# A change to a kernel

A Trainium2 kernel in raw Bass. Each change is traced through the code before it is run; then its result is given, and at the end why.

## The inputs

From the reference program:

~~~python
D_MODEL = 1024
BATCH = 1
SEQ = 1024
DEPTH = 1
MEM_LEN = 256
EXPAND = 2
D_MIX = EXPAND * D_MODEL
GLA_HEADS = 4
GLA_HEAD_K = 128
GLA_HEAD_V = 256
GLA_KEY_WIDTH = GLA_HEADS * GLA_HEAD_K
GLA_VAL_WIDTH = GLA_HEADS * GLA_HEAD_V
GLA_LOWRANK = 16
GLA_GATE_TAU = 16.0
HGRN_HEADS = 4
HGRN_HEAD_DIM = 128
HGRN_WIDTH = HGRN_HEADS * HGRN_HEAD_DIM
LB_FLOOR = 1e-30
XATTN_HEADS = 4
XATTN_HEAD_DIM = 128
XATTN_WIDTH = XATTN_HEADS * XATTN_HEAD_DIM
SPLIT_SIZES = (GLA_KEY_WIDTH, GLA_KEY_WIDTH, GLA_VAL_WIDTH, GLA_LOWRANK,
               HGRN_WIDTH, HGRN_WIDTH, HGRN_WIDTH,
               XATTN_WIDTH,
               D_MIX)
D_IN_PROJ = 6160
CHUNK = 16
NORM_EPS = 1e-6
PLE_DIM = 256
CHUNK_2 = 128
A_GROUPS = 8
A_GROUP_DIM = D_MODEL // A_GROUPS
A_WIDTH = A_GROUPS * A_GROUP_DIM
B_HEADS = 8
B_QK_DIM = 64
B_V_DIM = 2 * B_QK_DIM
B_QK_WIDTH = B_HEADS * 2 * B_QK_DIM
B_WIDTH = B_HEADS * B_V_DIM
Q_BLOCK = 128
ROPE_THETA = 10000.0
LN_EPS = 1e-5
RMS_EPS = 1e-5
def setup_inputs(seed=0):
    out = dict(first_inputs(seed))
    for name, value in second_inputs(seed + 1).items():
        if name != "x":
            out[name + "_2"] = value
    return out
def setup_inputs(seed=0):
    import zlib
    import numpy as np
    out = dict(_drawn_inputs(seed))
    spreads = {}
    factors = {'gla_b_gate': 3.449,
     'a_ln_g_2': 35.718,
     'a_ln_b_2': 64.0,
     'a_b_s_2': 8.0,
     'b_lam_q1_2': 3.693,
     'b_lam_k1_2': 8.0,
     'b_lam_q2_2': 64.0,
     'b_lam_k2_2': 64.0,
     'b_subln_g_2': 8.0}
    for name, (base, spread) in spreads.items():
        noise = np.random.default_rng([zlib.crc32(name.encode()), seed]).standard_normal(out[name].shape)
        drawn = base * np.exp(spread * noise) if base else spread * noise
        out[name] = __import__('jax').numpy.asarray(drawn.astype(out[name].dtype))
    for name, factor in factors.items():
        out[name] = (out[name] * factor).astype(out[name].dtype)
    return out
~~~

## The kernel

This version passes the check below. Parts that the changes do not touch are left out, as marked.

~~~python
from contextlib import ExitStack
import concourse.bass as bass
import concourse.mybir as mybir
import numpy as np
F32 = mybir.dt.float32
F32R = mybir.dt.float32r
I32 = mybir.dt.int32
ACT = mybir.ActivationFunctionType
ALU = mybir.AluOpType
AX = mybir.AxisListType
P = 128
TOK = 1024
D = 1024
KT = D // P
NT = TOK // P
HALF = 512
CB = 256
SLOTS = 4
# ... lines 19 to 24 left out
HEADS = 4
LEVELS = 7
CH = HALF // P
B_HEADS = 8
# ... lines 29 to 35 left out
Q1, K1, HQ, HF, XQ, GATE = 0, 512, 1024, 1536, 2048, 2560
ROWS1 = GATE + 2 * D
UA, ZA, ZB, GA, GB = 0, 1024, 2048, 3072, 4096
ROWS2 = GB + D
VA, QH, KH, VH, PG = 0, D, 2 * D, 3 * D, 4 * D
NORM, MEMN, GLAB, HLB, GLAN, HGN, XAN, SUBG, E1, E2, ROOT = 0, 8, 16, 20, 24, 26, 27, 28, 29, 30, 31
def build(nc, I, out):
    def dram(name, shape):
        return nc.dram_tensor(name, shape, F32, kind="Internal").ap()
    feat1 = dram("feat1", [ROWS1, TOK])
    tok1 = dram("tok1", [TOK, 1536])
# ... lines 47 to 50 left out
    feat2 = dram("feat2", [ROWS2, TOK])
    tok2 = dram("tok2", [TOK, 5 * D])
    ybT = dram("ybT", [D, TOK])
    prodA = dram("prodA", [D, TOK])
    prodB = dram("prodB", [D, TOK])
    ctx = ExitStack()
    with ctx:
# ... lines 58 to 61 left out
        ident = sb("ident", [P, P])
# ... lines 63 to 68 left out
        small = sb("small", [P, 64])
        at_hi = sb("at_hi", [P, KT, TOK], F32R)
        at_lo = sb("at_lo", [P, KT, TOK], F32R)
        w_raw = sb("w_raw", [P, 2, KT, CB])
        w_hi = [sb(f"w_hi{b}", [P, KT, CB], F32R) for b in range(2)]
        w_lo = [sb(f"w_lo{b}", [P, KT, CB], F32R) for b in range(2)]
# ... lines 75 to 111 left out
            X = sb("X", [P, NT, D], F32, own)
# ... lines 113 to 131 left out
        with ExitStack() as own:
            dq = sb("da_q", [P, NT, 2, 2, 32], F32, own)
            dk = sb("da_k", [P, NT, 2, 2, 32], F32, own)
            dtq = sb("da_tq", [P, 4, NT, 2, 32], F32, own)
            dtk = sb("da_tk", [P, 4, NT, 2, 32], F32, own)
            dqT = sb("da_qT", [P, TOK], F32, own)
            dkT = sb("da_kT", [P, TOK], F32, own)
            dv = sb("da_v", [P, NT, P], F32, own)
            dp = sb("da_p", [P, 2, TOK], F32, own)
            da = sb("da_a", [P, TOK], F32, own)
            daT = sb("da_aT", [P, NT, P], F32, own)
            dg = sb("da_gate", [P, TOK], F32, own)
            dy = sb("da_y", [P, TOK], F32, own)
            don = sb("da_on", [P, 2, P], F32, own)
            djunk = sb("da_junk", [P, P], F32, own)
# ... lines 147 to 156 left out
        ps_a = bank(2, 2)
        ps_b = bank(4, 2)
        ps_6, ps_7 = bank(6)[:, 0, :], bank(7)[:, 0, :]
# ... lines 160 to 165 left out
        def give_credits(eng, engine):
            for s, credit in credits.get(engine, []):
                eng.sem_inc(s, credit)
        w_loaded = [sem("w_loaded0"), sem("w_loaded1")]
        w_high = sem("w_high")
        w_split = credited("w_split", "pool", 2)
        tile_done = credited("tile_done", "pe", 8)
        tile_out = credited("tile_out", "act", 2)
        stored = [credited(f"stored{n}", "act", 16) for n in range(SLOTS)]
# ... lines 175 to 185 left out
        def phase_end(eng, n):
            eng.drain().then_inc(phase, 1)
            eng.wait_ge(phase, 5 * n)
        def root(pool, to, of, eps, sem_, between):
            shape = list(of.shape)
            pool.tensor_tensor(to, of, cols[:, eps:eps + 1].broadcast_to(shape), ALU.add).then_inc(sem_, 1)
            pool.wait_ge(sem_, between)
# ... lines 193 to 301 stand in the diff
                with act.Fori(0, s.n // 2) as it:
                    for b in range(2):
# ... lines 304 to 326 stand in the diff
        scaled, mem_tp, mem_ev, mem_prod, mem_out = (
            sem(n) for n in ("scaled", "mem_tp", "mem_ev", "mem_prod", "mem_out"))
        def p0_sp(sp):
            sp.dma_start(mem_in[:], I["mem"].rearrange("(t p) d -> p t d", p=P)).then_inc(mem_ld, 16)
            for to, of in ((ident, "ident"), (cols, "cols"), (causal, "causal"), (w_up, "w_up")):
                sp.dma_start(to[:], I[of]).then_inc(consts_in, 16)
            for n in range(2):
                sp.dma_start(w_mem[:, n, :, :].rearrange("p k n -> p (k n)"),
# ... lines 335 to 341 stand in the diff
                             I["w_mem"][(n + 2) * P:(n + 3) * P, :]).then_inc(memw_ld[n], 16)
        def p0_act(act):
            junk = stage[:].rearrange("p (a b) n -> p a (b n)", a=2)
            for t in range(MT + NT):
# ... lines 346 to 348 left out
                nc.scalar.activation(junk[:, t % 2], mem_in[:, t, :] if t < MT else x0[:, t - MT, :], ACT.Square,
                                     scale=D ** -0.5, accum_out=small[:, t:t + 1]).then_inc(ss_done, 1)
            act.wait_ge(consts_in, 64)
            for k in range(KT):
                act.wait_ge(mem_tp, k + 1)
                nc.scalar.activation(mem_t[:, k, :], ps_fill[k % 4][:, 0:MEM], ACT.Copy,
                                     scale=cols[:, MEMN + k:MEMN + k + 1]).then_inc(mem_ev, 1)
            for n in range(2 * KT):
                act.wait_ge(fill_tp, n + 1)
                nc.scalar.activation(at_hi[:, n % KT, n // KT * HALF:(n // KT + 1) * HALF], ps_fill[n % 4], ACT.Copy,
                                     scale=cols[:, NORM + n % KT:NORM + n % KT + 1]).then_inc(fill_hi, 1)
            for b in range(2):
                act.wait_ge(w_loaded[b], 16)
                nc.scalar.activation(w_hi[b][:], w_raw[:, b, :, :], ACT.Copy).then_inc(w_high, 1)
        def p0_dve(dve):
# ... lines 364 to 368 left out
            for n in range(8):
                dve.wait_ge(mem_prod, n + 1)
                if n < 4:
                    to, of = mkT[:, n, :], ps_6 if n % 2 == 0 else ps_7
                else:
                    blk, t = (n - 4) // 2, n % 2
                    to, of = mv[:, t, blk * CB:(blk + 1) * CB], ps_6 if n % 2 == 0 else ps_7
# ... lines 376 to 382 left out
        def p0_pe(pe):
# ... lines 384 to 393 left out
            for n in range(8):
                blk = n // 2
# ... lines 396 to 861 left out
        def fill_high(act, loads):
            for k in range(KT):
                act.wait_ge(fill_in[k % 2], 16 * ((loads + k) // 2 + 1))
                nc.scalar.activation(at_hi[:, k, :], fill[:, k % 2, :], ACT.Copy).then_inc(fill_hi, 1)
# ... lines 866 to 870 left out
        def p4_sp(sp):
            sp.dma_start(X[:], I["x"].rearrange("(t p) d -> p t d", p=P)).then_inc(x_in, 16)
# ... lines 873 to 875 left out
            all_products(sp, gemm_out[0])
            fill_load(sp, mixT[D:2 * D, :], FILLED1, KT)
            gemm_sp(sp, gemm_out[1])
            for t in range(NT):
                sp.wait_ge(n_scaled, t + 1)
                sp.dma_start(x2_dram[t * P:(t + 1) * P, :], X[:, t, :]).then_inc(x2_st, 16)
            sp.wait_ge(x2_st, 16 * NT)
        def p4_act(act):
            fill_high(act, 0)
            gemm_act(act, gemm_out[0])
# ... lines 886 to 892 stand in the diff
                nc.scalar.activation(xj[:], X[:, t, :], ACT.Square, scale=D ** -0.5,
                                     accum_out=small[:, t:t + 1]).then_inc(n_ss, 1)
            for n in range(2 * KT):
                act.wait_ge(fill_tp, 2 * KT + n + 1)
                nc.scalar.activation(at_hi[:, n % KT, n // KT * HALF:(n // KT + 1) * HALF], ps_fill[n % 4],
                                     ACT.Copy).then_inc(fill_hi, 1)
        def p4_dve(dve):
            fill_low(dve, FILLED0)
            dve.wait_ge(x_in, 16)
            gemm_dve_add(dve, gemm_out[0])
# ... lines 903 to 911 left out
            for n in range(2 * KT):
                k, h = n % KT, n // KT
                dve.wait_ge(fill_hi, FILLED2 + n + 1)
                part = slice(h * HALF, (h + 1) * HALF)
# ... lines 916 to 932 left out
        def p7_sp(sp):
# ... lines 934 to 938 left out
            with sp.Fori(0, NT) as it:
                row = sp.snap(it * P)
# ... lines 941 to 994 left out
        d_const, d_in, d_in_v = sem("d_const"), sem("d_in"), sem("d_in_v")
        d_tab, d_taba = sem("d_tab"), sem("d_taba")
        d_rq = sem("d_rq")
        d_rk = sem("d_rk")
        d_tq, d_tk = sem("d_tq"), sem("d_tk")
        d_eq = credited("d_eq", "act", 1)
        d_ek = credited("d_ek", "dve", 1)
# ... lines 1002 to 1004 left out
        d_e = credited("d_e", "act", 2)
        d_a = credited("d_a", "dve", 1)
        d_at = credited("d_at", "pe", 1)
        d_ate = credited("d_ate", "act", 1)
        d_o = credited("d_o", "pe", 1)
        d_ss, d_rs = sem("d_ss"), sem("d_rs")
        d_on = credited("d_on", "dve", 1)
        d_F = credited("d_F", "pe", 2)
        d_y = credited("d_y", "dve", 1)
        d_st = credited("d_st", "act", 16)
        DSCALE = DK ** -0.5
        AT_GROUPS = sum((qb + 4) // 4 for qb in range(NT))
        def p8_sp(sp):
# ... lines 1018 to 1034 stand in the diff
            for n, (a, b) in enumerate(((x1, c), (x2, s), (x2, c), (x1, s))):
                eng.tensor_tensor(tmp[:, n], a, b, ALU.mult).then_inc(done, 1)
            eng.wait_ge(done, it * 6 + 4)
            eng.tensor_tensor(x1, tmp[:, 0], tmp[:, 1], ALU.subtract).then_inc(done, 1)
# ... lines 1039 to 1050 stand in the diff
            turns = dang[:, 1]
            link(dve, nc.vector.tensor_tensor(dang[:, 0], dpos[:].rearrange("p (t o) -> p t o", o=1).broadcast_to([P, NT, 32]),
                                              dfr[:].broadcast_to([P, NT, 32]), ALU.mult))
            for n in range(2):
                shift = 0.25 if n == 0 else 0.0
                to = dcs[:, n, :, 0, :]
                link(dve, nc.vector.tensor_scalar(turns, dang[:, 0], 1 / (2 * np.pi), shift, ALU.mult, ALU.add))
                link(dve, nc.vector.tensor_scalar(turns, turns, ROUND, None, ALU.add))
                link(dve, nc.vector.tensor_scalar(turns, turns, ROUND, None, ALU.subtract))
                link(dve, nc.vector.scalar_tensor_tensor(to, turns, -TWO_PI_HI, dang[:, 0], ALU.mult, ALU.add))
# ... lines 1061 to 1066 left out
            nc.vector.tensor_reduce(dlam[:, 0:2], dlv[:, 0:4:2, :], AX.X, ALU.add).then_inc(d_tab, 1)
# ... lines 1068 to 1071 left out
            with dve.Fori(0, B_HEADS) as it:
                dve.wait_ge(d_in, it * 32 + 32)
                rope(dve, dq, dtq, d_rq, it)
                dve.wait_ge(d_tk, it + 1)
                nc.vector.tensor_copy(dkT[:], ps_b[:].rearrange("p a n -> p (a n)")).then_inc(d_ek, 1)
                scores_max(dve, it, 0)
                for qb in range(NT):
                    n = (qb + 1) * P
                    dve.wait_ge(d_e, it * 16 + (2 * qb + 4))
                    nc.vector.reciprocal(small[:, 8:10], small[:, 4:6]).then_inc(d_x, 1)
# ... lines 1082 to 1086 left out
                    dve.wait_ge(d_at, it * AT_GROUPS + (sum((q + 4) // 4 for q in range(qb)) + 1))
                    nc.vector.scalar_tensor_tensor(da[:, 0:n], dp[:, 0, 0:n], small[:, 8:9], dp[:, 1, 0:n], ALU.mult,
                                                   ALU.add).then_inc(d_a, 1)
                    if qb < NT - 1:
                        scores_max(dve, it, qb + 1)
                    dve.wait_ge(d_rs, it * 16 + (2 * qb + 2))
                    dve.wait_ge(d_F, it * 8 + (qb + 1))
                    nc.vector.tensor_scalar(don[:, qb % 2, :], ps_7[:, 0:P], small[:, 13:14], None, ALU.mult).then_inc(d_on, 1)
                    if qb == 0:
                        dve.wait_ge(d_in_v, it * 32 + 32)
                        dve.wait_ge(d_st, it * 16 + 16)
                    dve.wait_ge(d_F, it * 8 + (qb + 3))
                    tok = slice(qb * P, (qb + 1) * P)
                    nc.vector.scalar_tensor_tensor(dy[:, tok], ps_7[:, P:2 * P], dlam[:, 6:7], dg[:, tok], ALU.mult,
                                                   ALU.mult).then_inc(d_y, 1)
        def scores_max(dve, it, qb):
            for m, ps in enumerate((ps_a, ps_b)):
# ... lines 1104 to 1109 left out
                nc.vector.reduce_max(small[:, m:m + 1], flat[:, 0:(qb + 1) * P], AX.X).then_inc(d_x, 1)
                dve.wait_ge(d_x, x + 2)
                nc.vector.tensor_scalar(small[:, 2 + m:3 + m], small[:, m:m + 1], -DSCALE, None, ALU.mult).then_inc(d_nm, 1)
        def p8_act(act):
            act.wait_ge(d_tab, 1)
            for n in range(2):
# ... lines 1116 to 1144 stand in the diff
            for m, ps in enumerate((ps_a, ps_b)):
                act.wait_ge(d_nm, it * 16 + (2 * qb + m + 1))
                n = (qb + 1) * P
                nc.scalar.activation(dp[:, m, 0:n], ps[:].rearrange("p a n -> p (a n)")[:, 0:n], ACT.Exp,
# ... lines 1149 to 1188 stand in the diff
                pe.wait_ge(d_e, it * 16 + (2 * qb + m + 1))
                rows = slice(m * DK, (m + 1) * DK)
                for a in range(0, n, HALF):
                    w = min(HALF, n - a)
                    last = nc.tensor.matmul(ps[:, a // HALF, 0:w], dqT[rows, qb * P:(qb + 1) * P], dkT[rows, a:a + w],
                                            start=True, stop=True)
                last.then_inc(d_s, 1)
# ... lines 1196 to 1198 left out
        def p9_sp(sp):
# ... lines 1200 to 1209 left out
            sp.dma_start(X[:], x2_dram.rearrange("(t p) d -> p t d", p=P)).then_inc(x_in, 16)
# ... lines 1211 to 1238 left out
        def p9_act(act):
# ... lines 1240 to 1242 left out
            for k in range(KT):
                act.wait_ge(m_sum, 2 * k + 2)
                nc.scalar.activation(at_hi[:, k, :], fill[:, k % 2, :], ACT.Copy).then_inc(fill_hi, 1)
            gemm_act(act, gemm_last)
        def p9_dve(dve):
# ... lines 1248 to 1261 left out
            for t in range(NT):
                dve.wait_ge(p_prod, t + 1)
                dve.wait_ge(pg_in, 16 * (t + 1))
                link(dve, nc.vector.tensor_tensor(fill[:, t % 2, :], ps_a[:].rearrange("p a n -> p (a n)"),
                                                  fill[:, t % 2, :], ALU.mult))
                nc.vector.scalar_tensor_tensor(X[:, t, :], X[:, t, :], ALPHA, fill[:, t % 2, :], ALU.mult,
                                               ALU.add).then_inc(p_out, 1)
# ... lines 1269 to 1275 stand in the diff
                    last = nc.vector.bn_stats(st[:, 6 * n:6 * n + 6], X[:, t, n * HALF:(n + 1) * HALF])
                link(dve, last)
                nc.vector.bn_aggr(small[:, 0:2], st).then_inc(n_var, 1)
                dve.wait_ge(n_root, 2 * t + 2)
                link(dve, nc.vector.tensor_scalar(X[:, t, :], X[:, t, :], small[:, 0:1], small[:, 2:3], ALU.subtract, ALU.mult))
                link(dve, nc.vector.tensor_tensor(X[:, t, :], X[:, t, :], bc[:, 0, :], ALU.mult))
                nc.vector.tensor_tensor(X[:, t, :], X[:, t, :], bc[:, 1, :], ALU.add).then_inc(n_out, 1)
        block = ctx.enter_context(nc.Block())
        @block.sync
        def _(sp):
# ... lines 1286 to 1294 left out
            p4_sp(sp)
            phase_end(sp, 5)
# ... lines 1297 to 1306 stand in the diff
        def _(pool):
            give_credits(pool, "pool")
            p0_pool(pool)
            phase_end(pool, 1)
            low_of(pool, gemm1)
# ... lines 1312 to 1316 left out
            low_of(pool, gemm_out[0] + gemm_out[1])
            for t in range(NT):
                pool.wait_ge(n_ss, t + 1)
                root(pool, small[:, 16 + t:17 + t], small[:, t:t + 1], E1, n_rs, 2 * t + 1)
# ... lines 1321 to 1330 stand in the diff
            for t in range(NT):
                pool.wait_ge(n_var, t + 1)
                root(pool, small[:, 2:3], small[:, 1:2], E2, n_root, 2 * t + 1)
        @block.scalar
        def _(act):
# ... lines 1336 to 1343 left out
            phase_end(act, 4)
            p4_act(act)
# ... lines 1346 to 1356 stand in the diff
        def _(dve):
            give_credits(dve, "dve")
# ... lines 1359 to 1364 left out
            p3_dve(dve)
            phase_end(dve, 4)
# ... lines 1367 to 1375 stand in the diff
        def _(pe):
            give_credits(pe, "pe")
# ... lines 1378 to 1384 left out
            phase_end(pe, 4)
            p4_pe(pe)
# ... lines 1387 to 1395 stand in the diff
    k, n = w.shape
    kt = k // P
    return np.ascontiguousarray(w.reshape(kt, P, n // width, width).transpose(2, 1, 0, 3)).reshape(n // width * P, kt * width)
def columns(v):
    return v.reshape(-1, P).T
def level_masks():
    j, i = np.arange(P)[:, None], np.arange(P)[None, :]
    masks = [(j // (2 * s) == i // (2 * s)) & (j % (2 * s) < s) & (i % (2 * s) >= s) for s in (P >> (n + 1) for n in range(LEVELS))]
    return np.stack(masks + [i == j], 1).astype(np.float32).reshape(P, -1)
def kernel(**inputs):
    import concourse.bacc as bacc
    from concourse.bass_utils import run_bass_kernel_spmd
# ... lines 1408 to 1422 stand in the diff
        "final_norm": a["final_norm_w"],
        "pT": a["p_2"][0, 0].T, "w_ple": a["w_ple_2"][0],
        "positions": a["positions_2"][0].reshape(NT, P).T,
# ... lines 1426 to 1428 left out
        "lam": np.concatenate([a[f"b_lam_{n}_2"][0] for n in ("q1", "k1", "q2", "k2")]),
        "ln_g": a["ln_g_2"][0], "ln_b": a["ln_b_2"][0],
        "ident": np.eye(P, dtype=np.float32),
# ... lines 1432 to 1438 left out
    feed, I = {}, {}
# ... lines 1440 to 1442 left out
        I[name] = nc.dram_tensor(f"in_{name}", v.shape, mybir.dt.from_np(v.dtype), kind="ExternalInput").ap()
# ... lines 1444 to 1447 left out
~~~

## The check

Each version is built for the chip and then run in the instruction-level simulator with its race detector on. The run must end, and the outputs must be finite and agree with the reference within bounds. A version can fail by a data race, a semaphore race, a deadlock, NaN or inf, wrong values, a read of memory that it has not written, or a refusal by the build. The simulator fills memory that was never written with NaN and refuses most reads of bytes that still belong to an earlier tile.

## Change 1, to the kernel above

~~~diff
--- before.py
+++ after.py
@@ -193,109 +193,112 @@
             pool.tensor_tensor(to, to, cols[:, ROOT:ROOT + 1].broadcast_to(shape), ALU.pow).then_inc(sem_, 1)
         class Segment:
             g, u = 0, 0
-            def __init__(self, w, blk, n, form, func, dest, at, scale=1.0):
-                self.w, self.blk, self.n, self.form, self.func = w, blk, n, form, func
-                self.dest, self.at, self.scale = dest, at, scale
-                self.g0, self.u0 = Segment.g, Segment.u
+            def __init__(self, n, form, func, dest, at, scale=1.0):
+                self.n, self.form, self.func, self.dest, self.at, self.scale = n, form, func, dest, at, scale
+                self.place(Segment.g, Segment.u, 2, 0)
                 Segment.g += n
                 Segment.u += n if func is not None else 0
+                self.u_end = Segment.u
+            def place(self, g, u, stride, it0):
+                self.first, self.stride = g, stride
+                self.g0, self.u0, self.at0 = g - it0 * stride, u - it0 * stride, self.at - it0 * 2 * CB
+        def alternate(segs, it0):
+            g, u = segs[0].first, segs[0].u0
+            for n, s in enumerate(segs):
+                s.place(g + 2 * n, u + 2 * n, 2 * len(segs), it0)
+            return segs
         Segment.g = Segment.u = 0
         gemm1 = [
-            Segment(I["w1"], 0, 2, "F", ACT.Copy, feat1, Q1, P ** -0.5),
-            Segment(I["w1"], 2, 2, "F", ACT.Copy, feat1, K1),
-            Segment(I["w1"], 8, 4, "F", ACT.Copy, feat1, HQ),
-            Segment(I["w1"], 4, 4, "T", ACT.Copy, tok1, 0),
-            Segment(I["w1"], 12, 2, "T", ACT.Copy, tok1, D),
-            Segment(I["w1"], 14, 2, "F", ACT.Copy, feat1, XQ),
-            Segment(I["w1"], 16, 8, "F", ACT.Silu, feat1, GATE),
+            Segment(2, "F", ACT.Copy, feat1, Q1, P ** -0.5),
+            Segment(2, "F", ACT.Copy, feat1, K1),
+            Segment(4, "F", ACT.Copy, feat1, HQ),
+            Segment(4, "T", ACT.Copy, tok1, 0),
+            Segment(2, "T", ACT.Copy, tok1, D),
+            Segment(2, "F", ACT.Copy, feat1, XQ),
+            Segment(8, "F", ACT.Silu, feat1, GATE),
         ]
-        gemm_out = [[Segment(I["w_out1"], 4 * h, 4, "T", None, None, 0)] for h in range(2)]
+        gemm_out = [[Segment(4, "T", None, None, 0)] for h in range(2)]
         gemm2 = [
-            Segment(I["w2"], 12, 12, "T", ACT.Copy, tok2, QH),
-            Segment(I["w2"], 4, 4, "T", ACT.Gelu, tok2, VA),
-            Segment(I["w2"], 0, 4, "F", ACT.Gelu, feat2, UA),
-            Segment(I["w2"], 8, 4, "F", ACT.Silu, feat2, ZA),
-            Segment(I["w2"], 24, 4, "F", ACT.Silu, feat2, ZB),
-            Segment(I["w2"], 28, 8, "F", ACT.Sigmoid, feat2, GA),
-            Segment(I["w_pg"], 0, 4, "T", ACT.Sigmoid, tok2, PG),
+            Segment(12, "T", ACT.Copy, tok2, QH),
+            Segment(4, "F", ACT.Silu, feat2, ZB),
         ]
-        gemm_a = [Segment(I["w_ba"], 0, 4, "F", ACT.Copy, prodA, 0)]
-        gemm_b = [Segment(I["w_bb"], 0, 4, "F", ACT.Copy, prodB, 0)]
-        gemm_last = [Segment(I["w_out2"], 0, 2, "T", None, None, 0),
-                     Segment(I["w_out2"], 2, 2, "T", None, None, 2 * CB)]
-        every = gemm1 + gemm_out[0] + gemm_out[1] + gemm2 + gemm_a + gemm_b + gemm_last
-        def load_blocks(sp, s, first, last):
-            if first == last:
-                return
-            with sp.Fori(first, last) as it:
-                for b in range(2):
-                    row = sp.snap((it * 2 + (s.blk + b)) * P)
-                    sp.wait_ge(w_split, it * 2 + (s.g0 + b + 1))
-                    sp.dma_start(w_raw[:, b, :, :].rearrange("p k n -> p (k n)"),
-                                 s.w[bass.ds(row, P), :]).then_inc(w_loaded[b], 16)
+        beside_attention = (
+            (0, 2, alternate([Segment(4, "T", ACT.Gelu, tok2, VA), Segment(4, "F", ACT.Gelu, feat2, UA)], 0)),
+            (2, 4, alternate([Segment(4, "F", ACT.Silu, feat2, ZA), Segment(4, "T", ACT.Sigmoid, tok2, PG)], 2)),
+            (4, 8, alternate([Segment(8, "F", ACT.Sigmoid, feat2, GA)], 4)),
+        )
+        gemm_a = [Segment(4, "F", ACT.Copy, prodA, 0)]
+        gemm_b = [Segment(4, "F", ACT.Copy, prodB, 0)]
+        gemm_last = [Segment(4, "T", None, None, 0)]
+        BLOCKS = Segment.g
+        def load_pair(sp, pair):
+            for b in range(2):
+                row = sp.snap(pair * (2 * P) + b * P)
+                sp.wait_ge(w_split, pair * 2 + (b + 1))
+                sp.dma_start(w_raw[:, b, :, :].rearrange("p k n -> p (k n)"),
+                             I["weights"][bass.ds(row, P), :]).then_inc(w_loaded[b], 16)
         def gemm_sp(sp, segs):
-            load_blocks(sp, segs[0], 1, segs[0].n // 2)
-            for s in segs[1:]:
-                load_blocks(sp, s, 0, s.n // 2)
-            after = every.index(segs[-1]) + 1
-            if after < len(every):
-                load_blocks(sp, every[after], 0, 1)
+            with sp.Fori(segs[0].first // 2 + 1, min((segs[-1].first + segs[-1].n) // 2 + 1, BLOCKS // 2)) as pair:
+                load_pair(sp, pair)
         def split_low(pool, it, b):
             pool.wait_ge(w_high, it * 2 + (b + 1))
             pool.tensor_tensor(w_lo[b][:], w_raw[:, b, :, :], w_hi[b][:].bitcast(F32),
                                ALU.subtract).then_inc(w_split, 1)
         def low_of(pool, segs):
-            first = segs[0].g0 // 2 + 1
-            last = min((segs[-1].g0 + segs[-1].n) // 2 + 1, Segment.g // 2)
-            with pool.Fori(first, last) as it:
+            with pool.Fori(segs[0].first // 2 + 1, min((segs[-1].first + segs[-1].n) // 2 + 1, BLOCKS // 2)) as it:
                 for b in range(2):
                     split_low(pool, it, b)
-        def split_high(act, it, b, g):
-            act.wait_ge(w_loaded[b], it * 16 + (g // 2 + 1) * 16)
+        def split_high(act, s, it, b):
+            act.wait_ge(tile_done, it * (4 * s.stride) + (4 * (s.g0 + b) + 12))
+            act.wait_ge(w_loaded[b], it * (8 * s.stride) + (s.g0 // 2 + 2) * 16)
             nc.scalar.activation(w_hi[b][:], w_raw[:, b, :, :], ACT.Copy).then_inc(w_high, 1)
-        def gemm_tile(pe, s, it, b, i):
-            if i == 0:
-                pe.wait_ge(w_split, it * 2 + (s.g0 + b + 3))
-            pe.wait_ge(tile_out, it * 8 + (4 * (s.g0 + b) + i + 1))
+        PARTS = 4
+        def gemm_part(pe, s, it, b, i, part):
+            if part == 0:
+                if i == 0:
+                    pe.wait_ge(w_split, it * s.stride + (s.g0 + b + 3))
+                pe.wait_ge(tile_out, it * (4 * s.stride) + (4 * (s.g0 + b) + i + 1))
             if s.form == "F":
                 f, h = i // 2, i % 2
-                for k in range(KT):
+                for k in range(part * KT // PARTS, (part + 1) * KT // PARTS):
                     wh, wl = [x[b][:, k, f * P:(f + 1) * P] for x in (w_hi, w_lo)]
                     ah, al = [x[:, k, h * HALF:(h + 1) * HALF] for x in (at_hi, at_lo)]
                     nc.tensor.matmul(ps_gemm[i % 2], wh, ah, start=(k == 0), stop=False)
                     nc.tensor.matmul(ps_gemm[i % 2], wh, al, start=False, stop=False)
                     last = nc.tensor.matmul(ps_gemm[i % 2], wl, ah, start=False, stop=(k == KT - 1))
             else:
-                for j in range(2):
+                for n in range(part * 2 * KT // PARTS, (part + 1) * 2 * KT // PARTS):
+                    j, k = n // KT, n % KT
                     t = 2 * i + j
                     o = ps_gemm[i % 2][:, j * CB:(j + 1) * CB]
-                    for k in range(KT):
-                        wh, wl = [x[b][:, k, :] for x in (w_hi, w_lo)]
-                        ah, al = [x[:, k, t * P:(t + 1) * P] for x in (at_hi, at_lo)]
-                        nc.tensor.matmul(o, ah, wh, start=(k == 0), stop=False)
-                        nc.tensor.matmul(o, ah, wl, start=False, stop=False)
-                        last = nc.tensor.matmul(o, al, wh, start=False, stop=(k == KT - 1))
-            last.then_inc(tile_done, 1)
+                    wh, wl = [x[b][:, k, :] for x in (w_hi, w_lo)]
+                    ah, al = [x[:, k, t * P:(t + 1) * P] for x in (at_hi, at_lo)]
+                    nc.tensor.matmul(o, ah, wh, start=(k == 0), stop=False)
+                    nc.tensor.matmul(o, ah, wl, start=False, stop=False)
+                    last = nc.tensor.matmul(o, al, wh, start=False, stop=(k == KT - 1))
+            if part == PARTS - 1:
+                last.then_inc(tile_done, 1)
         def gemm_pe(pe, segs):
             for s in segs:
                 with pe.Fori(0, s.n // 2) as it:
                     for b in range(2):
                         for i in range(4):
-                            gemm_tile(pe, s, it, b, i)
+                            for part in range(PARTS):
+                                gemm_part(pe, s, it, b, i, part)
         def evacuate(act, s, it, b, i):
             t = 4 * (s.g0 + b) + i
-            act.wait_ge(tile_done, it * 8 + (t + 9))
-            act.wait_ge(stored[i], it * 32 + (s.u0 + b + 1) * 16)
+            act.wait_ge(tile_done, it * (4 * s.stride) + (t + 9))
+            act.wait_ge(stored[i], it * (16 * s.stride) + (s.u0 + b + 1) * 16)
             nc.scalar.activation(stage[:, i, :], ps_gemm[i % 2], s.func, scale=s.scale).then_inc(tile_out, 1)
             if s.form == "F":
-                row = it * (2 * CB) + (s.at + b * CB + (i // 2) * P)
+                row = it * (2 * CB) + (s.at0 + b * CB + (i // 2) * P)
                 to = s.dest[bass.ds(row, P), (i % 2) * HALF:(i % 2 + 1) * HALF]
                 of = stage[:, i, :]
             else:
-                col = it * (2 * CB) + (s.at + b * CB)
+                col = it * (2 * CB) + (s.at0 + b * CB)
                 to = s.dest[2 * i * P:2 * (i + 1) * P, bass.ds(col, CB)].rearrange("(t p) n -> p t n", p=P)
                 of = stage[:, i, :].rearrange("p (t n) -> p t n", t=2)
-            act.wait_ge(tile_out, it * 8 + (t + 3))
+            act.wait_ge(tile_out, it * (4 * s.stride) + (t + 3))
             act.dma_start(to, of).then_inc(stored[i], 16)
         def gemm_act(act, segs):
             for s in segs:
@@ -304,23 +307,30 @@
                         if s.func is not None:
                             for i in range(4):
                                 evacuate(act, s, it, b, i)
-                        if s is not every[-1]:
-                            act.wait_ge(tile_done, it * 8 + (4 * (s.g0 + b) + 12))
-                            split_high(act, it, b, s.g0 + 2)
+                        if s not in gemm_last:
+                            split_high(act, s, it, b)
+        def beside_part(pe, segs, it, n):
+            pair, b, i, part = n // (8 * PARTS), n // (4 * PARTS) % 2, n // PARTS % 4, n % PARTS
+            gemm_part(pe, segs[pair], it, b, i, part)
+        def beside_out(act, segs, it, n):
+            pair, b, i = n // 8, n // 4 % 2, n % 4
+            evacuate(act, segs[pair], it, b, i)
+            if i == 3:
+                split_high(act, segs[pair], it, b)
         def gemm_dve_add(dve, segs):
             for s in segs:
                 with dve.Fori(0, s.n // 2) as it:
                     for b in range(2):
                         for i in range(4):
                             dve.wait_ge(tile_done, it * 8 + (4 * (s.g0 + b) + i + 9))
-                            x = X[:, 2 * i:2 * i + 2, bass.ds(it * (2 * CB) + (s.at + b * CB), CB)]
+                            x = X[:, 2 * i:2 * i + 2, bass.ds(it * (2 * CB) + (s.at0 + b * CB), CB)]
                             nc.vector.tensor_tensor(x, ps_gemm[i % 2].rearrange("p (t n) -> p t n", t=2), x,
                                                     ALU.add).then_inc(tile_out, 1)
         def all_stored(eng, segs):
             for n in range(SLOTS):
-                eng.wait_ge(stored[n], 16 * (segs[-1].u0 + segs[-1].n + 1))
+                eng.wait_ge(stored[n], 16 * (segs[-1].u_end + 1))
         def all_products(eng, segs):
-            eng.wait_ge(tile_done, 4 * (segs[-1].g0 + segs[-1].n) + 8)
+            eng.wait_ge(tile_done, 4 * (segs[-1].first + segs[-1].n) + 8)
         consts_in, mem_ld, ss_done, rs_done = (sem(n) for n in ("consts_in", "mem_ld", "ss_done", "rs_done"))
         x_ld = [sem(f"x_ld{t}") for t in range(NT)]
         memw_ld = [sem("memw_ld0"), sem("memw_ld1")]
@@ -335,7 +345,8 @@
                              I["w_mem"][n * P:(n + 1) * P, :]).then_inc(memw_ld[n], 16)
             for t in range(NT):
                 sp.dma_start(x0[:, t, :], I["x"][t * P:(t + 1) * P, :]).then_inc(x_ld[t], 16)
-            load_blocks(sp, every[0], 0, 1)
+            with sp.Fori(0, 1) as pair:
+                load_pair(sp, pair)
             for n in range(2):
                 sp.wait_ge(mem_prod, 2 * n + 2)
                 sp.dma_start(w_mem[:, n, :, :].rearrange("p k n -> p (k n)"),
@@ -886,7 +897,7 @@
             all_products(act, gemm_out[0])
             fill_high(act, KT)
             gemm_act(act, gemm_out[1])
-            act.wait_ge(tile_out, 4 * (gemm_out[1][0].g0 + 4) + 2)
+            act.wait_ge(tile_out, 4 * (gemm_out[1][0].first + 4) + 2)
             for t in range(NT):
                 if t:
                     act.wait_ge(n_ss, t)
@@ -1018,17 +1029,17 @@
             for to, of in ((dposi[:], I["positions"]), (dfr[:, 0, :], I["freq"].partition_broadcast(P)),
                            (dlv[:].rearrange("p a n -> p (a n)"), I["lam"].partition_broadcast(P))):
                 sp.dma_start(to, of).then_inc(d_const, 16)
-            with sp.Fori(0, B_HEADS) as it:
-                row = sp.snap(it * P)
-                sp.wait_ge(d_ek, it + 1)
-                sp.wait_ge(d_eq, it + 1)
-                for to, at in ((dq, QH), (dk, KH)):
-                    sp.dma_start(to[:].rearrange("p t m a n -> p t (m a n)"),
-                                 tok2[:, at:at + D].rearrange("(t p) n -> p t n", p=P)[:, :, bass.ds(row, P)]).then_inc(d_in, 16)
-                sp.wait_ge(d_o, it * 8 + 1)
-                sp.dma_start(dv[:], tok2[:, VH:VH + D].rearrange("(t p) n -> p t n", p=P)[:, :, bass.ds(row, P)]).then_inc(d_in_v, 16)
-                sp.wait_ge(d_y, it * 8 + 1)
-                sp.dma_start(dg[:], feat2[ZB:ZB + D, :][bass.ds(row, P), :]).then_inc(d_in_v, 16)
+            for h0, h1, segs in beside_attention:
+                with sp.Fori(h0, h1) as it:
+                    row = sp.snap(it * P)
+                    sp.wait_ge(d_ek, it + 1)
+                    sp.wait_ge(d_eq, it + 1)
+                    for to, at in ((dq, QH), (dk, KH)):
+                        sp.dma_start(to[:].rearrange("p t m a n -> p t (m a n)"),
+                                     tok2[:, at:at + D].rearrange("(t p) n -> p t n", p=P)[:, :, bass.ds(row, P)]
+                                     ).then_inc(d_in, 16)
+                    for n in range(len(segs)):
+                        load_pair(sp, it * len(segs) + (segs[0].g0 // 2 + n + 1))
         def rope(eng, x, tmp, done, it):
             x1, x2 = x[:, :, :, 0, :], x[:, :, :, 1, :]
             c, s = [dcs[:, n].broadcast_to([P, NT, 2, 32]) for n in range(2)]
@@ -1039,12 +1050,17 @@
             eng.tensor_tensor(x2, tmp[:, 2], tmp[:, 3], ALU.add).then_inc(done, 1)
         def p8_pool(pool):
             pool.wait_ge(d_taba, 3)
-            with pool.Fori(0, B_HEADS) as it:
-                pool.wait_ge(d_in, it * 32 + 32)
-                rope(pool, dk, dtk, d_rk, it)
-                for qb in range(NT):
-                    pool.wait_ge(d_ss, it * 8 + (qb + 1))
-                    root(pool, small[:, 13:14], small[:, 12:13], E2, d_rs, it * 16 + (2 * qb + 1))
+            for h0, h1, segs in beside_attention:
+                every = NT // (2 * len(segs))
+                with pool.Fori(h0, h1) as it:
+                    pool.wait_ge(d_in, it * 32 + 32)
+                    rope(pool, dk, dtk, d_rk, it)
+                    for qb in range(NT):
+                        pool.wait_ge(d_ss, it * 8 + (qb + 1))
+                        root(pool, small[:, 13:14], small[:, 12:13], E2, d_rs, it * 16 + (2 * qb + 1))
+                        if qb % every == every - 1:
+                            n = qb // every
+                            split_low(pool, it * len(segs) + (segs[0].g0 // 2 + n // 2 + 1), n % 2)
         def p8_dve(dve):
             dve.wait_ge(d_const, 48)
             link(dve, nc.vector.tensor_copy(dpos[:], dposi[:]))
@@ -1116,29 +1132,40 @@
                 nc.scalar.activation(dcs[:, n], dcs[:, n], ACT.Sin).then_inc(d_taba, 1)
             act.wait_ge(d_tab, 2)
             nc.scalar.activation(dlam[:, 2:4], dlam[:, 0:2], ACT.Exp).then_inc(d_taba, 1)
-            with act.Fori(0, B_HEADS) as it:
-                act.wait_ge(d_tq, it + 1)
-                nc.scalar.activation(dqT[:], ps_a[:].rearrange("p a n -> p (a n)"), ACT.Copy).then_inc(d_eq, 1)
-                g = 0
-                for qb in range(NT):
-                    n = (qb + 1) * P
-                    if qb == 0:
-                        attention_exp(act, it, qb)
-                    for j in range((qb + 4) // 4):
-                        w = min(4, qb + 1 - 4 * j)
-                        act.wait_ge(d_at, it * AT_GROUPS + (g + 2))
-                        if j == 0:
-                            act.wait_ge(d_o, it * 8 + (qb + 1))
-                        nc.scalar.activation(daT[:, 4 * j:4 * j + w, :].rearrange("p a n -> p (a n)"), ps_6[:, 0:w * P],
-                                             ACT.Copy).then_inc(d_ate, 1)
-                        g += 1
-                    if qb < NT - 1:
-                        attention_exp(act, it, qb + 1)
-                    act.wait_ge(d_o, it * 8 + (qb + 2))
-                    nc.scalar.activation(djunk[:], ps_7[:, 0:P], ACT.Square, scale=P ** -0.5,
-                                         accum_out=small[:, 12:13]).then_inc(d_ss, 1)
-                act.wait_ge(d_y, it * 8 + 9)
-                act.dma_start(ybT[bass.ds(it * P, P), :], dy[:]).then_inc(d_st, 16)
+            for h0, h1, segs in beside_attention:
+                with act.Fori(h0, h1) as it:
+                    per = len(segs)
+                    row = act.snap(it * P)
+                    act.wait_ge(d_o, it * 8 + 1)
+                    act.dma_start(dv[:], tok2[:, VH:VH + D].rearrange("(t p) n -> p t n", p=P)[:, :, bass.ds(row, P)]
+                                  ).then_inc(d_in_v, 16)
+                    act.wait_ge(d_y, it * 8 + 1)
+                    act.dma_start(dg[:], feat2[ZB:ZB + D, :][bass.ds(row, P), :]).then_inc(d_in_v, 16)
+                    act.wait_ge(d_tq, it + 1)
+                    nc.scalar.activation(dqT[:], ps_a[:].rearrange("p a n -> p (a n)"), ACT.Copy).then_inc(d_eq, 1)
+                    g = 0
+                    for qb in range(NT):
+                        n = (qb + 1) * P
+                        if qb == 0:
+                            attention_exp(act, it, qb)
+                        for j in range((qb + 4) // 4):
+                            w = min(4, qb + 1 - 4 * j)
+                            act.wait_ge(d_at, it * AT_GROUPS + (g + 2))
+                            if j == 0:
+                                act.wait_ge(d_o, it * 8 + (qb + 1))
+                            nc.scalar.activation(daT[:, 4 * j:4 * j + w, :].rearrange("p a n -> p (a n)"), ps_6[:, 0:w * P],
+                                                 ACT.Copy).then_inc(d_ate, 1)
+                            g += 1
+                        if qb < NT - 1:
+                            attention_exp(act, it, qb + 1)
+                        for n in range(per - 1):
+                            beside_out(act, segs, it, per * qb + n)
+                        act.wait_ge(d_o, it * 8 + (qb + 2))
+                        nc.scalar.activation(djunk[:], ps_7[:, 0:P], ACT.Square, scale=P ** -0.5,
+                                             accum_out=small[:, 12:13]).then_inc(d_ss, 1)
+                        beside_out(act, segs, it, per * qb + per - 1)
+                    act.wait_ge(d_y, it * 8 + 9)
+                    act.dma_start(ybT[bass.ds(it * P, P), :], dy[:]).then_inc(d_st, 16)
             act.wait_ge(d_st, 16 * (B_HEADS + 1))
         def attention_exp(act, it, qb):
             act.wait_ge(d_a, it * 8 + (qb + 1))
@@ -1149,40 +1176,48 @@
                                      bias=small[:, 2 + m:3 + m], scale=DSCALE,
                                      accum_out=small[:, 4 + m:5 + m]).then_inc(d_e, 1)
         def p8_pe(pe):
-            with pe.Fori(0, B_HEADS) as it:
-                pe.wait_ge(d_e, it * 16 + 2)
-                for x, ps, done, ready in ((dq, ps_a, d_tq, d_rq), (dk, ps_b, d_tk, d_rk)):
-                    pe.wait_ge(ready, it * 6 + 6)
-                    for t in range(NT):
-                        last = nc.tensor.transpose(ps[:, t // 4, (t % 4) * P:(t % 4 + 1) * P],
-                                                   x[:, t].rearrange("p m a n -> p (m a n)"), ident[:])
-                    last.then_inc(done, 1)
-                pe.wait_ge(d_eq, it + 2)
-                pe.wait_ge(d_ek, it + 2)
-                attention_scores(pe, it, 0)
-                g = 0
-                for qb in range(NT):
-                    if qb < NT - 1:
-                        attention_scores(pe, it, qb + 1)
-                    pe.wait_ge(d_a, it * 8 + (qb + 2))
-                    for j in range((qb + 4) // 4):
-                        w = min(4, qb + 1 - 4 * j)
+            for h0, h1, segs in beside_attention:
+                with pe.Fori(h0, h1) as it:
+                    pe.wait_ge(d_e, it * 16 + 2)
+                    for x, ps, done, ready in ((dq, ps_a, d_tq, d_rq), (dk, ps_b, d_tk, d_rk)):
+                        pe.wait_ge(ready, it * 6 + 6)
+                        for t in range(NT):
+                            last = nc.tensor.transpose(ps[:, t // 4, (t % 4) * P:(t % 4 + 1) * P],
+                                                       x[:, t].rearrange("p m a n -> p (m a n)"), ident[:])
+                        last.then_inc(done, 1)
+                    pe.wait_ge(d_eq, it + 2)
+                    pe.wait_ge(d_ek, it + 2)
+                    attention_scores(pe, it, 0)
+                    per = len(segs) * PARTS
+                    g = 0
+                    for qb in range(NT):
+                        if qb < NT - 1:
+                            attention_scores(pe, it, qb + 1)
+                        for n in range(per // 2):
+                            beside_part(pe, segs, it, qb * per + n)
+                        pe.wait_ge(d_a, it * 8 + (qb + 2))
+                        for j in range((qb + 4) // 4):
+                            w = min(4, qb + 1 - 4 * j)
+                            pe.wait_ge(d_ate, it * AT_GROUPS + (g + 1))
+                            for b in range(w):
+                                kb = 4 * j + b
+                                last = nc.tensor.transpose(ps_6[:, b * P:(b + 1) * P], da[:, kb * P:(kb + 1) * P], ident[:])
+                            last.then_inc(d_at, 1)
+                            g += 1
+                        for n in range(per // 2, per * 3 // 4):
+                            beside_part(pe, segs, it, qb * per + n)
                         pe.wait_ge(d_ate, it * AT_GROUPS + (g + 1))
-                        for b in range(w):
-                            kb = 4 * j + b
-                            last = nc.tensor.transpose(ps_6[:, b * P:(b + 1) * P], da[:, kb * P:(kb + 1) * P], ident[:])
-                        last.then_inc(d_at, 1)
-                        g += 1
-                    pe.wait_ge(d_ate, it * AT_GROUPS + (g + 1))
-                    if qb == 0:
-                        pe.wait_ge(d_in_v, it * 32 + 32)
-                    pe.wait_ge(d_on, it * 8 + (qb + 1))
-                    pe.wait_ge(d_y, it * 8 + (qb + 1))
-                    for kb in range(qb + 1):
-                        last = nc.tensor.matmul(ps_7[:, 0:P], daT[:, kb, :], dv[:, kb, :], start=(kb == 0), stop=(kb == qb))
-                    last.then_inc(d_o, 1)
-                    pe.wait_ge(d_on, it * 8 + (qb + 2))
-                    nc.tensor.transpose(ps_7[:, P:2 * P], don[:, qb % 2, :], ident[:]).then_inc(d_F, 1)
+                        if qb == 0:
+                            pe.wait_ge(d_in_v, it * 32 + 32)
+                        pe.wait_ge(d_on, it * 8 + (qb + 1))
+                        pe.wait_ge(d_y, it * 8 + (qb + 1))
+                        for kb in range(qb + 1):
+                            last = nc.tensor.matmul(ps_7[:, 0:P], daT[:, kb, :], dv[:, kb, :], start=(kb == 0), stop=(kb == qb))
+                        last.then_inc(d_o, 1)
+                        for n in range(per * 3 // 4, per):
+                            beside_part(pe, segs, it, qb * per + n)
+                        pe.wait_ge(d_on, it * 8 + (qb + 2))
+                        nc.tensor.transpose(ps_7[:, P:2 * P], don[:, qb % 2, :], ident[:]).then_inc(d_F, 1)
         def attention_scores(pe, it, qb):
             n = (qb + 1) * P
             for m, ps in enumerate((ps_a, ps_b)):
@@ -1269,7 +1304,7 @@
             dve.wait_ge(p_out, NT)
             gemm_dve_add(dve, gemm_last)
             dve.wait_ge(bc_in, 48)
-            dve.wait_ge(tile_out, 4 * Segment.g + 2)
+            dve.wait_ge(tile_out, 4 * BLOCKS + 2)
             for t in range(NT):
                 st = small[:, 16:28]
                 for n in range(2):
@@ -1297,10 +1332,11 @@
             gemm_sp(sp, gemm2)
             all_stored(sp, gemm2)
             phase_end(sp, 6)
+            p8_sp(sp)
+            all_stored(sp, beside_attention[-1][2])
+            phase_end(sp, 7)
             p7_sp(sp)
             gemm_sp(sp, gemm_a)
-            phase_end(sp, 7)
-            p8_sp(sp)
             phase_end(sp, 8)
             p9_sp(sp)
         @block.gpsimd
@@ -1321,10 +1357,10 @@
             phase_end(pool, 5)
             low_of(pool, gemm2)
             phase_end(pool, 6)
+            p8_pool(pool)
+            phase_end(pool, 7)
             p7_pool(pool)
             low_of(pool, gemm_a)
-            phase_end(pool, 7)
-            p8_pool(pool)
             phase_end(pool, 8)
             low_of(pool, gemm_b)
             low_of(pool, gemm_last)
@@ -1346,11 +1382,11 @@
             phase_end(act, 5)
             gemm_act(act, gemm2)
             phase_end(act, 6)
+            p8_act(act)
+            phase_end(act, 7)
             p7_act(act)
             gemm_act(act, gemm_a)
             all_stored(act, gemm_a)
-            phase_end(act, 7)
-            p8_act(act)
             phase_end(act, 8)
             p9_act(act)
         @block.vector
@@ -1367,9 +1403,9 @@
             p4_dve(dve)
             phase_end(dve, 5)
             phase_end(dve, 6)
+            p8_dve(dve)
+            phase_end(dve, 7)
             p7_dve(dve)
-            phase_end(dve, 7)
-            p8_dve(dve)
             phase_end(dve, 8)
             p9_dve(dve)
         @block.tensor
@@ -1387,9 +1423,9 @@
             phase_end(pe, 5)
             p5_pe(pe)
             phase_end(pe, 6)
+            p8_pe(pe)
+            phase_end(pe, 7)
             p7_pe(pe)
-            phase_end(pe, 7)
-            p8_pe(pe)
             phase_end(pe, 8)
             p9_pe(pe)
 def blocks(w, width=CB):
@@ -1408,15 +1444,21 @@
     a = {k: np.asarray(v) for k, v in inputs.items()}
     w1, w2 = a["w_in"][0], a["w_in_2"][0]
     glr = slice(2048, 2064)
-    w1_wide = np.concatenate([w1[:, :2048], w1[:, 2064:]], 1)
+    main = np.concatenate([w1[:, :2048], w1[:, 2064:]], 1)
+    gate_p = a["w_ple_gate_2"][0]
+    weights = np.concatenate([blocks(w) for w in (
+        main[:, 0:1024], main[:, 2048:3072], main[:, 1024:2048], main[:, 3072:],
+        a["w_out"][0][:D], a["w_out"][0][D:],
+        w2[:, 3072:7168],
+        w2[:, 1024:1536], w2[:, 0:512], w2[:, 1536:2048], w2[:, 512:1024],
+        w2[:, 2048:2560], gate_p[:, :512], w2[:, 2560:3072], gate_p[:, 512:],
+        w2[:, 7168:],
+        a["w_branch_a_2"][0], a["w_branch_b_2"][0], a["w_out_2"][0])], 0)
     arrays = {
         "x": a["x"][0], "mem": a["mem"][0],
-        "w1": blocks(w1_wide), "w_glr": blocks(w1[:, 2048:2048 + P], P),
+        "weights": weights, "w_glr": blocks(w1[:, 2048:2048 + P], P),
         "w_up": a["gla_w_gate_up"][0],
         "w_mem": blocks(a["w_mem_kv"][0]),
-        "w_out1": np.concatenate([blocks(a["w_out"][0][h * D:(h + 1) * D]) for h in range(2)], 0),
-        "w2": blocks(w2), "w_pg": blocks(a["w_ple_gate_2"][0]),
-        "w_ba": blocks(a["w_branch_a_2"][0]), "w_bb": blocks(a["w_branch_b_2"][0]), "w_out2": blocks(a["w_out_2"][0]),
         "cols": np.concatenate([columns(v) for v in (
             a["norm_w"][0], a["mem_norm_w"][0], a["gla_b_gate"][0], a["hgrn_lower_bounds"][0], a["gla_norm_w"][0],
             a["hgrn_norm_w"][0], a["xattn_norm_w"][0], a["b_subln_g_2"][0], np.repeat(np.float32([EPS1, EPS2, -0.5]), P))], 1),
~~~

### Trace

1. Hunks in order.
 - Segment loses `w, blk`; it gains `place`, `stride`, `at0`, `u_end`. `alternate` interleaves pairs of segments.
 - gemm2 shrinks to QH/KH/VH and ZB. VA, UA, ZA, PG and GA move to `beside_attention`. gemm_last becomes one segment of 4 blocks.
 - Loads go through `load_pair` from one array `I["weights"]` (w_raw, w_split, w_loaded).
 - `split_high` takes `s` and includes the tile_done wait. `gemm_part` cuts a tile into 4 parts (ps_gemm, w_split, tile_out, tile_done).
 - `evacuate` uses strides (stored, stage). `gemm_act` tests `s not in gemm_last`.
 - `beside_part` and `beside_out` are new. `gemm_dve_add` uses at0; `all_stored` and `all_products` use u_end and first.
 - p0, p4 and p9 change only constants or the first load.
 - p8 sp/pool/act/pe: three Fori loops over heads 0-2, 2-4, 4-8 with gemm work inside. The dv and dg loads move to the ACT queue.
 - p8 runs before p7 on every engine. The host packs `weights`.

2. Block numbers. gemm1 has 2+2+4+4+2+2+8 = 24 blocks (0-23), gemm_out 24-31, gemm2 32-47, beside 48-71, gemm_a 72-75, gemm_b 76-79, gemm_last 80-83, so BLOCKS = 84. In group one VA gets `place(48, 40, 4, 0)` and UA `place(50, 42, 4, 0)`: head 0 takes 48-51, head 1 takes 52-55. In group two ZA gets g0 = 56-8 = 48, and at it=2 that gives 48+8 = 56. In group three GA gets g0 = 64-8 = 56, and at it=4 it gives 64; at0 = 3072-2048 = 1024, and row 4*512+1024 = 3072 is GA. The indices are right.

3. Does `weights` follow that order? Main columns 0:1024, 2048:3072, 1024:2048, 3072: are old blocks 0-3, 8-11, 4-7, 12-23, as gemm1 had them. Then come the w_out halves, w2 3072:7168 (old 12-27), VA/UA by 512 columns, ZA/gate by 512, then 7168: (old 28-35), and branch a, branch b, w_out_2. It matches, and each array has 1024 rows.

4. Are all pairs loaded exactly once? p0 loads pair 0; gemm1 1-12; gemm_out 13-14 and 15-16; gemm2 17-24. In p8, `it * len(segs) + (segs[0].g0 // 2 + n + 1)` gives 25,26 at it=0; 27,28; 29,30; 31,32; then 4+28+1 = 33 through 36 at it=7. gemm_a's range is 37-38, gemm_b's 39-40, gemm_last's 41. Forty-two pairs. The wait `pair * 2 + (b + 1)` with 2 credits asks that block g-2 be split before its raw buffer is refilled, which covers the overwrite.

5. Does p8 itself stall? At it=0, w_split is 2+50 = 52, because gemm2's low_of ends with pair 24. PE puts tiles 0 and 1 in qb=0, tiles 2 and 3 in qb=1, so block 48 ends in qb=1. ACT's n=3 has i=3 there, and `split_high` waits tile_done ≥ 4*48+12 = 204, which is 8 credits plus 4*49. It waits w_loaded ≥ 26*16, the twenty-sixth load of that buffer. Pool at qb=1 calls `split_low(…25, 0)`, which wants w_high ≥ 51: blocks 0 to 50. Its root for the same qb came first, so DVE and PE are not held. PE first wants block 50 at qb=4 with w_split ≥ 53, which pool met at qb=1. Block 51 is split at qb=3 and used at qb=6.

6. The heads 4-7 have per=1 on ACT and 4 parts per qb on PE: one tile per qb, blocks ending at qb=3 and 7, pool splitting at the same qb. ACT takes the tile after its Square; PE issues the last part after d_o and before waiting d_on. Pool's root needs d_ss, which ACT posts before `beside_out`. No cycle appears. The first ACT tile at per=2 lies before the d_o wait, and its four parts precede PE's d_a wait, so it too finishes.

7. Are the PSUM groups sound when attention transposes fall between parts? The gemm uses ps_gemm, whose definition is left out, and the other work uses ps_a, ps_b, ps_6, ps_7 (banks 2-7). In form T the j=0 group ends (k=7, part 1) before j=1 starts, so clearing the bank's written bits with the second `start` only makes later overwriting of its own columns; the Trainium skill's PSUM page says data is kept. That closes it.

8. Does the moved order lose a producer? p7's inputs UA, VA, ZA are stored in p8; `all_stored(sp, beside_attention[-1][2])` waits 16*(64+1) on each slot before phase 7. p8 reads QH, KH, VH and ZB, covered by `all_stored(sp, gemm2)` with u_end 40. The dv overwrite waits d_o ≥ it*8+1 and dg waits d_y ≥ it*8+1, the same values as before, now on ACT. The lifetimes of p7's hidden buffers are left out, but phase_end separates them.

9. Now the high splits at the tail. Removed: `if s is not every[-1]:`; added: `if s not in gemm_last: split_high(act, s, it, b)`. Formerly gemm_last was two segments of 2 blocks, so its first segment still split the second's pair. Now the only segment has n=4 and is in gemm_last. Does anything split blocks 82 and 83? Each block g processed on ACT splits g+2. p0 does 0 and 1; gemm1 gives 24, gemm_out 8, gemm2 16, beside 24, gemm_a 4, gemm_b 4. That is 2+80 = 82 increments of w_high, through block 81. gemm_last adds none.

10. Who needs more? `low_of(pool, gemm_last)` runs pair from 80//2+1 = 41 to min(43, 42) = 42, so pair 41. `split_low` waits `w_high` ≥ 41*2+1 = 83. The count stops at 82, and `w_high = sem("w_high")` is not `credited`. Pool waits for ever. w_split stays at 2+82 = 84.

11. On PE, gemm_last at it=1, b=0, i=0, part 0 waits w_split ≥ 1*2 + (80+0+3) = 85. It is never met, so tile_done stops at 8+4*82, DVE's `gemm_dve_add` waits beyond it, and no output is stored. Could a hidden line help? `gemm_act(act, gemm_last)` is the last line of p9_act, and the lines left out before it are unchanged ones that would need the new `split_high` signature; raising w_high there would also precede gemm_last's use of the buffers. Nothing printed supplies the two increments.

12. Weighing: steps 2 to 8 found nothing that fails earlier, and the lack of two w_high increments holds on every schedule. The forecast is a hang in phase 9, with pool at w_high ≥ 83 and PE at w_split ≥ 85.

Verdict before the run: it deadlocks (chance of passing: 3 in 100).

### Result

The version deadlocked.

~~~text
DeadlockException: Deadlock detected!
simulate(): machine quiescent with 7 timeline(s) still parked — deadlock:
  The program has branches, so an instruction said to be still to come may never run.
  Core 0: PL is stuck at I-1749 (TensorTensor, kernel.py:245): w_high (Sem102) is 82 and must be >= 83. Everything found on this core that adds to it has run; ACT I-4894 (Activation, kernel.py:254) is the last in program order.
  Core 0: SP is stuck at I-804 (DMACopy, kernel.py:1258): n_out (Sem193) is 0 and must be >= 1. DVE I-6679 (TensorTensor, kernel.py:1317) would add 1, but comes 31 instructions after I-14735, where DVE is stuck; 7 more instructions would add to it.
  Core 0: DVE is stuck at I-14735 (FusedRegOps, just before kernel.py:327): tile_done (Sem104) is 336 and must be >= 337. PE I-14060 (Matmult, kernel.py:278) adds 1 on each pass of its loop, and PE is stuck in that loop at I-14795; 7 more instructions would add to it.
  Core 0: PE is stuck at I-14795 (FusedRegOps, just before kernel.py:276): w_split (Sem103) is 84 and must be >= 85. PL I-1749 (TensorTensor, kernel.py:245) would add 1, but PL is stuck at it; 1 more instruction would add to it.
  Core 0: ACT is stuck at I-14429 (EventSemaphore): barrier_Pool_Activation_PE_DVE_SP_release (Sem97) is 0 and must be >= 1. PL I-14438 (EventSemaphore) would add 4, but comes 23 instructions after I-1749, where PL is stuck.
~~~

## Trying a fix

Steps 9 to 11 found it: `w_high` stays at 82 where PL must see 83, so `w_split` stays at 84 where PE needs 85, and `tile_done` at 336 holds DVE. The repair must split blocks 82 and 83 once each, during the first pair of `gemm_last`.

~~~diff
--- before.py
+++ after.py
@@ -230,5 +230,5 @@
         gemm_a = [Segment(4, "F", ACT.Copy, prodA, 0)]
         gemm_b = [Segment(4, "F", ACT.Copy, prodB, 0)]
-        gemm_last = [Segment(4, "T", None, None, 0)]
+        gemm_last = [Segment(2, "T", None, None, 0), Segment(2, "T", None, None, 2 * CB)]
         BLOCKS = Segment.g
         def load_pair(sp, pair):
@@ -308,5 +308,5 @@
                             for i in range(4):
                                 evacuate(act, s, it, b, i)
-                        if s not in gemm_last:
+                        if s is not gemm_last[-1]:
                             split_high(act, s, it, b)
         def beside_part(pe, segs, it, n):
~~~

Segment 80-81 now splits 82 and 83, after `tile_done` 332 and 336 and `w_loaded` 42*16, all reachable. `w_high` reaches 84, so the waits for 83 and 84 pass; the last segment adds nothing. `BLOCKS` stays 84, load and low ranges are unchanged, and `at0` 512 addresses the same columns as before. The remaining risk is wrong values or a race in the final phase, which the hang hid; the recount of order and packing finds neither. Chance of passing: 90 in 100.

The patched version passed the check.

The pass confirms that `w_high` lacked two increments; the patched version was not run on a chip. The patch cures the fault: the splits of blocks 82 and 83 now happen, with no wait beyond those they need. It gives up only the one-segment form of `gemm_last`; the shared `weights` array and the work beside attention stay. Both edits ran together, so neither is proven alone.

## Why change 1 failed

A wait above the total of its increments never ends; this follows from the code and the message. A chip would hang as well (not run): the Trainium skill's page on hangs lists unsatisfiable semaphore waits as a cause. Before the change, two segments of 2 blocks with `if s is not every[-1]:` let the first split the last pair.

The trace in hindsight. The forecast of the hang was right. Steps 9 and 10 decided it by counting the increments of `w_high` against pool's last wait, and step 11 followed the stall to PE and DVE.

Step 11 reasoned partly by guess about the lines left out of `p9_act`; the message settles it, since everything found that adds to `w_high` has run. Step 7 rested on the unseen definition of `ps_gemm`, and step 8 left unseen buffer lifetimes to `phase_end`. The run reached the last product, so no earlier wait held for ever. The patched version, alike outside the two repaired places, supports the other closings in the simulator only.

To carry over. When segments of a look-ahead loop are merged and the test that skips the look-ahead for the last one is rewritten, count the producer's increments to the end and compare them with the consumer's last wait.
